# A change to a kernel

A Trainium2 kernel in Tile. Each change is traced through the code before it is run; then its result is given, and at the end why.

## The inputs

From the reference program:

~~~python
D_MODEL = 1024
BATCH = 1
SEQ = 1024
DEPTH = 1
SSM_D_INNER = D_MODEL
SSM_HEAD_DIM = 64
SSM_HEADS = SSM_D_INNER // SSM_HEAD_DIM
SSM_GROUPS = 4
SSM_D_STATE = 128
SSM_CONV = 4
SSM_CHUNK = 128
SSM_CONV_DIM = SSM_D_INNER + 2 * SSM_GROUPS * SSM_D_STATE
SB_HEAD_DIM = 128
SB_HEADS = 4
SB_QBLK = 128
NSA_HEAD_DIM = 64
NSA_Q_HEADS = 8
NSA_KV_HEADS = 2
CMP_STRIDE = 16
CMP_LEN = 2 * CMP_STRIDE
SEL_BLOCK = 64
N_SEL = 8
WINDOW = 512
NSA_QBLK = 32
D_FF = 11 * D_MODEL // 4
FFN_CONV = 3
NORM_EPS = 1e-6
NEG = -1e30
BIG = 1e30
IN_SPLIT_SIZES = (SSM_D_INNER, SSM_CONV_DIM, SSM_HEADS, 3 * SB_HEADS * SB_HEAD_DIM,
                  NSA_Q_HEADS * NSA_HEAD_DIM, 6 * NSA_KV_HEADS * NSA_HEAD_DIM, 3 * NSA_Q_HEADS, 3 * D_MODEL)
D_IN = sum(IN_SPLIT_SIZES)
kernel_name = "hybrid_ssd_stickbreak_nsa_block"
~~~

The reference program's inputs, by name, type and shape:

~~~text
x: float32 [1, 1024, 1024]
pre_mix_norm: float32 [1, 1024]
w_in: float32 [1, 1024, 9000]
ssm_conv_w: float32 [1, 4, 2048]
ssm_conv_b: float32 [1, 2048]
ssm_dt_bias: float32 [1, 16]
ssm_a_log: float32 [1, 16]
ssm_d: float32 [1, 16]
ssm_norm: float32 [1, 1024]
cmp_pos_k: float32 [1, 32, 64]
cmp_w1_k: float32 [1, 2048, 64]
cmp_w2_k: float32 [1, 64, 64]
cmp_pos_v: float32 [1, 32, 64]
cmp_w1_v: float32 [1, 2048, 64]
cmp_w2_v: float32 [1, 64, 64]
w_br_ssm: float32 [1, 1024, 1024]
w_br_sb: float32 [1, 512, 1024]
w_br_nsa: float32 [1, 512, 1024]
w_out: float32 [1, 1024, 1024]
post_mix_norm: float32 [1, 1024]
pre_ffn_norm: float32 [1, 1024]
ffn_w_up: float32 [1, 1024, 5632]
ffn_conv_w: float32 [1, 3, 5632]
ffn_conv_b: float32 [1, 5632]
ffn_w_down: float32 [1, 2816, 1024]
post_ffn_norm: float32 [1, 1024]
~~~

## The kernel

This version passes the check below. Parts that the changes do not touch are left out, as marked.

~~~python
import itertools
from contextlib import ExitStack, nullcontext
import numpy as np
import concourse.bass as bass
import concourse.tile as tile
from concourse import mybir
from concourse._compat import with_exitstack
F32 = mybir.dt.float32
R32 = mybir.dt.float32r
BF = mybir.dt.bfloat16
AF = mybir.ActivationFunctionType
OP = mybir.AluOpType
AX = mybir.AxisListType.X
PSUM = bass.MemoryType.PSUM
DRAM = bass.MemoryType.DRAM
# ... lines 16 to 22 left out
PV_PRE, PV_FFN, PV_SSM, PV_D, PV_CW, PV_CB, PV_FW, PV_FB, PV_PM, PV_PF = np.cumsum(
    [0, 8, 8, 8, 8, 64, 16, 132, 44, 8]).tolist()
PV_N = PV_PF + 8
C_TI, C_MD, C_ME, C_TS, C_NT, C_SM = [128 * i for i in range(6)]
C_N = 7 * 128
SWAP = 32, 127
def consts():
# ... lines 30 to 33 left out
    key[list(SWAP)] = SWAP[::-1]
# ... lines 35 to 63 left out
    bias = b.reshape(2, 4, 8, 128, 64).transpose(0, 2, 3, 1, 4).reshape(16, 128, 256)
# ... lines 65 to 69 left out
    add = np.where(valid, np.where(forced, f(1e30), f(0)), f(NEG)).astype(f)
    fa = np.stack([fac, add], 1).reshape(8, 128, 32).transpose(1, 0, 2).reshape(128, 256)
    some = (p >= 31).astype(f)[:, None]
    return dict(c_tab=tab, c_aug=aug, c_qa=qa.reshape(128, 192), c_bias=np.ascontiguousarray(bias),
                c_fa=np.ascontiguousarray(fa), c_some=some)
def layout(a):
# ... lines 76 to 85 left out
    x = g.pop("x")[0]
# ... lines 87 to 135 left out
DOWN = [(0, 2), (2, 4)]
LAST = [(0, 512), (512, 768), (768, 1024)]
START_GATES = 1
N_GATES = 12
SB_GATES = (12, 14, 16, 18, 22, 24)
SB_LATE = 24
NSA_FILL = (2, 0)
NSA_SLOTS = 9
NSA_LAG = 3
NSA_EARLY = 32
NSA_LEAD = 0
NSA_SWITCH = (10, 1)
# ... lines 148 to 156 stand in the diff
U0_BUFS = 6
U1_BUFS = 2
SNAPS = 6
OSQ = 6
ORDER7 = (1, 2, 6, 7, 5, 4, 3)
N_FIRST = 4
SB_SLO = 1
SB_WLO = 0
O_POOL = (0, 2)
# ... lines 166 to 169 left out
def trunk(ctx: ExitStack, tc: tile.TileContext, A: dict, outT: bass.AP, dbg=None):
    nc = tc.nc
    act = nc.scalar.activation
    V, P = nc.vector, nc.gpsimd
    in_order = [False]
    def pe(f):
        def g(*a, **k):
            i = f(*a, **k)
            return tc.keep_in_program_order(i) if in_order[0] else i
        return g
    mm, tr = pe(nc.tensor.matmul), pe(nc.tensor.transpose)
    def fl(ap):
        return ap.bitcast(F32)
    cp = ctx.enter_context(tc.tile_pool(name="const", reuse_waits="tile", bufs=1))
    dram = ctx.enter_context(tc.tile_pool(name="scratch", reuse_waits="tile", bufs=1, space=DRAM))
    wp = ctx.enter_context(tc.tile_pool(name="w", reuse_waits="tile", bufs=1))
# ... lines 186 to 188 left out
    tp = mixers.enter_context(tc.tile_pool(name="tables", side="right", reuse_waits="tile", bufs=1))
# ... lines 190 to 195 left out
    ident = cp.tile([128, 128], F32, name="ident")
    tri_i = tab[:, C_TI:C_TI + 128]
# ... lines 198 to 200 left out
    def rsqrt_mean(r, v, ps, n):
        act(r, ps, AF.Ln, scale=1.0 / n, bias=eps)
        V.tensor_scalar(v, ps, 1.0 / n, EPS, op0=OP.mult, op1=OP.add)
        act(r, r, AF.Exp, scale=-0.5)
        V.tensor_tensor(v, v, r, op=OP.mult)
        V.scalar_tensor_tensor(v, v, -0.5, r, op0=OP.mult, op1=OP.mult)
        return V.scalar_tensor_tensor(r, v, 1.5, r, op0=OP.add, op1=OP.mult)
    def sigmoid(dst, src):
        act(dst, src, AF.Exp, scale=-1.0)
        act(dst, dst, AF.Ln, bias=1.0)
        act(dst, dst, AF.Exp, scale=-1.0)
    def pvc(base, i, n=1):
        return pv[:, base + i:base + i + n]
    scr = {}
    def scratch(name, shape):
        scr[name] = dram.tile(shape, F32, name=name, tag=name)
        return scr[name]
    y_d = scratch("y_d", [16 * 128, T])
    g_d = scratch("g_d", [24 * 128, T])
    x1_d = scratch("x1_d", [DM, T])
    if dbg is not None:
        dbg.update(scr)
    def load_w(src, n, tiles=None, raw=None):
# ... lines 224 to 229 left out
        for c in range(0, n, w):
            s = slice(c, c + w)
            (V if tiles else P).tensor_tensor(lo[:, s], raw[:, s], fl(hi[:, s]), op=OP.subtract)
        return hi, lo
    def fm_unit(pool, w, rhs, nk, halves=(0, 1)):
        hi, lo = w
        out = []
        for h in halves:
            ps = pool.tile([128, 512], F32, name="dense", tag="dense")
            for k in range(nk):
                s = slice(k * 128, (k + 1) * 128)
                for a, b in ((hi, 0), (hi, 1), (lo, 0)):
                    mm(ps, a[:, s], rhs(k, h)[b], start=k == 0 and a is hi and b == 0, stop=k == nk - 1 and a is lo)
            out.append(ps)
        return out
    def half_unit(pool, w, rhs, nk, h, out):
        ps = pool.tile([128, 512], F32, name="dense", tag="dense")
        out.append(ps)
        hi, lo = w
        for k in range(nk):
            s = slice(k * 128, (k + 1) * 128)
            for a, b in ((hi, 0), (hi, 1), (lo, 0)):
                mm(ps, a[:, s], rhs(k, h)[b], start=k == 0 and a is hi and b == 0, stop=k == nk - 1 and a is lo)
            yield
    def hs(h):
        return slice(h * 512, (h + 1) * 512)
    def conv(o, h, ps, taps, bias, halo):
        n = len(taps) - 1
        act(o, ps, AF.Identity, bias=bias, scale=taps[0])
# ... lines 259 to 264 left out
    st1 = ctx.enter_context(ExitStack())
    hx = ExitStack()
    hp = hx.enter_context(tc.tile_pool(name="hT", reuse_waits="tile", bufs=1))
    h_hi = hp.tile([128, 8, T], R32, name="h_hi")
    h_lo = hp.tile([128, 8, T], R32, name="h_lo")
    psd = st1.enter_context(tc.tile_pool(name="psd", reuse_waits="tile", bufs=2, space=PSUM))
    psa = st1.enter_context(tc.tile_pool(name="psa", reuse_waits="tile", bufs=1, space=PSUM))
    def h_rhs(k, h):
        s = slice(h * 512, (h + 1) * 512)
# ... lines 274 to 281 left out
    def ps_o():
        return ps_("o")
    def ps_b(dt=F32):
# ... lines 285 to 288 left out
    xp = early.enter_context(tc.tile_pool(name="xt", side="right", reuse_waits="tile", bufs=1))
# ... lines 290 to 292 left out
    tmw = start.enter_context(tc.tile_pool(name="tm_w", side="right", reuse_waits="tile", bufs=1))
    n1 = ExitStack()
    n1p = n1.enter_context(tc.tile_pool(name="n1", side="right", reuse_waits="tile", bufs=1))
# ... lines 296 to 350 left out
    def ps_d():
        return psd.tile([128, 512], F32, name="dense", tag="dense")
    def norm(h, ss):
        ps = ps_d()
        for n in range(4):
            mm(ps[:, n:n + 1], ss[:, n * 128:(n + 1) * 128], ones[:, 0:1], start=True, stop=True)
        rt, rq = [n1p.tile([128, 4], F32, name=f"r{n}", bufs=2) for n in "tq"]
        factor.append(rsqrt_mean(rt, ps[:, 4:8], ps[:, 0:4], DM))
        V.tensor_scalar(rq, rt, 0.125, None, op0=OP.mult)
        rb = n1p.tile([128, 4, 128], F32, name="rb")
        act(rb, rt[:, :, None].to_broadcast([128, 4, 128]), AF.Copy)
        r = ps_b()
        for n in range(4):
            tr(r[:, n * 128:(n + 1) * 128], rb[:, n, :], ident)
        return rq, r
# ... lines 366 to 378 left out
        for n, ps in enumerate(itertools.chain(*pss)):
# ... lines 380 to 391 left out
    def unit_steps(u, evict):
        w = load_w(A["wfm"][u], 1024)
        for h in range(2):
            ps, = fm_unit(psd, w, h_rhs, 8, halves=(h,))
            evict(h, ps)
            yield
    def fine_steps(u, evict):
        w = load_w(A["wfm"][u], 1024)
        for h in range(2):
            out = []
            yield from half_unit(psd, w, h_rhs, 8, h, out)
            evict(h, out[0])
    class Fill:
        def __init__(self, *gens):
            self.g = itertools.chain(*gens)
        def take(self, n):
            for _ in itertools.islice(self.g, n):
                pass
# ... lines 410 to 413 left out
    def weights7(wx, src0, src1, n):
        raws = []
        for m, src in enumerate((src0, src1)):
# ... lines 417 to 419 left out
            raws.append(raw)
        a11, a12, a21, a22 = [r[:, s] for r in raws for s in (slice(0, n), slice(n, 2 * n))]
# ... lines 422 to 424 left out
        P.tensor_tensor(wlo, raws[0], fl(whi), op=OP.subtract)
# ... lines 426 to 428 left out
        u3, u1, u2, u4 = [x[:, s] for x in (f31, f24) for s in (slice(0, n), slice(n, 2 * n))]
        P.tensor_tensor(u1, a21, a22, op=OP.add)
        P.tensor_tensor(u2, u1, a11, op=OP.add)
        P.tensor_tensor(u4, u2, a12, op=OP.add)
        act(h24, f24, AF.Copy)
        P.tensor_tensor(l24, f24, fl(h24), op=OP.subtract)
        P.tensor_tensor(u3, a11, a21, op=OP.add)
        act(h31, f31, AF.Copy)
        P.tensor_tensor(l31, f31, fl(h31), op=OP.subtract)
        act(ahi, a22, AF.Copy)
        P.tensor_tensor(alo, a22, fl(ahi), op=OP.subtract)
        lo, up = slice(0, n), slice(n, 2 * n)
        return {1: (whi[:, lo], wlo[:, lo]), 2: (whi[:, up], wlo[:, up]), 3: (h24[:, up], l24[:, up]),
                4: (ahi, alo), 5: (h31[:, up], l31[:, up]), 6: (h24[:, lo], l24[:, lo]), 7: (h31[:, lo], l31[:, lo])}
    def product(ps, w, rhs, q, first):
        hi, lo = w[q]
        for k, b in enumerate(rhs[q]):
            s = slice(k * 128, (k + 1) * 128)
            for n, (x, y) in enumerate(((hi, b[0]), (hi, b[1]), (lo, b[0]))):
                mm(ps, x[:, s], y, start=first and k == 0 and n == 0, stop=k == len(rhs[q]) - 1 and n == 2,
                   skip_group_check=True)
# ... lines 450 to 454 left out
    gp = hx.enter_context(tc.tile_pool(name="gp", reuse_waits="tile", bufs=2))
    def gates(j0, j1, steps=unit_steps):
        for j in range(j0, j1):
            def evict(h, ps):
                e = gp.tile([128, 512], F32, name="gate_e")
                sigmoid(e, ps)
                nc.sync.dma_start(g_d[j * 128:(j + 1) * 128, hs(h)], e)
            yield from steps(U_GATE + j, evict)
    s_d = scratch("s_d", [24 * 128, T])
    def ssm_units():
        wx = early.enter_context(tc.tile_pool(name="wx0", side="right", reuse_waits="tile", bufs=2))
        ev = early.enter_context(tc.tile_pool(name="ev", side="right", reuse_waits="tile", bufs=2))
# ... lines 467 to 485 left out
        for q, m in itertools.product(range(4), (0, 2, 1)):
            u0 = 6 * q + 2 * m
            halos = [ev.tile([128, 4], F32, name="halo", bufs=4) for _ in range(2)]
            def evict(n, h, ps):
                o = ev.tile([128, 512], F32, name="o")
                if m < 2:
                    cu = q * 4 + 2 * m + n
                    conv(o, h, ps, [pvc(PV_CW, 4 * cu + 3 - d) for d in range(4)], pvc(PV_CB, cu), halos[n])
                act(o, o if m < 2 else ps, AF.Silu)
                nc.sync.dma_start(s_d[(u0 + n) * 128:(u0 + n + 1) * 128, hs(h)], o)
            w = weights7(wx, A["wfm"][U_SSM + u0], A["wfm"][U_SSM + u0 + 1], 512)
            x, y, z, v = ps_d(), ps_s(), ps_t(), (ps_o, ps_b)[m % 2]()
# ... lines 498 to 510 left out
            evict(1, 0, v)
            V.tensor_tensor(z, z, s3, op=OP.subtract)
            evict(1, 1, z)
            product(x, w, rhs, 3, False)
            evict(0, 1, x)
    ssm_units()
    tc.keep_in_program_order(nc.scalar.preload_act_table_set(TABLE))
    early.close()
    both = ExitStack()
# ... lines 520 to 529 stand in the diff
    V.tensor_copy(mask_d, tab[:, C_MD:C_MD + 128])
    nsa = ExitStack()
    nsa_stage(nc, tc, nsa, locals())
    nsa.close()
    hd = both.enter_context(tc.tile_pool(name="sb_ssd", side="right", reuse_waits="tile", bufs=2))
    def row_t(dt=F32):
        return hd.tile([128, 512], dt, name="row", bufs=26)
    def ssm_rows(q, ns, row=row_t):
        for n in ns:
            r = []
            for h in range(2):
                r.append(row())
                nc.sync.dma_start(r[h], s_d[(6 * q + n) * 128:(6 * q + n + 1) * 128, hs(h)])
            ssm[q].append(r)
# ... lines 544 to 549 left out
    lop = st2.enter_context(tc.tile_pool(name="lo", reuse_waits="tile", bufs=1))
    third = both.enter_context(tc.tile_pool(name="third", side="right", reuse_waits="tile", bufs=2))
# ... lines 552 to 564 left out
def nsa_stage(nc, tc, es, env):
    E = L(env)
    A, act, V, P, mm, tr, fl = E.A, E.act, E.V, E.P, E.mm, E.tr, E.fl
    ident, ps_s, ps_t, ps_o, ps_b, ps_tb = E.ident, E.ps_s, E.ps_t, E.ps_o, E.ps_b, E.ps_tb
    kp = es.enter_context(tc.tile_pool(name="nsa_k", reuse_waits="tile", bufs=1))
# ... lines 570 to 584 left out
    mask_e = kp.tile([128, 128], BF, name="mask_e")
    V.tensor_copy(mask_e, E.tab[:, C_ME:C_ME + 128])
    start = ExitStack()
    tmw = start.enter_context(tc.tile_pool(name="tm_w2", side="right", reuse_waits="tile", bufs=1))
    early = ExitStack()
    wk = early.enter_context(tc.tile_pool(name="nsa_w", side="right", reuse_waits="tile", bufs=1))
    ks_ = ExitStack()
    kt = ks_.enter_context(tc.tile_pool(name="nsa_kt", side="right", reuse_waits="tile", bufs=1))
# ... lines 593 to 603 left out
    ck = ck_.enter_context(tc.tile_pool(name="cmp", reuse_waits="tile", bufs=1))
    pos = ck.tile([128, 2, 2, 8, 2], F32, name="pos")
    nc.sync.dma_start(pos.rearrange("p s b l q -> p (s b l q)"), A["pos"])
    half = [slice(0, 64), slice(64, 128)]
    for s in range(2):
# ... lines 609 to 614 left out
        def evict(h, ps):
            for b, g, q in itertools.product(range(2), range(2), range(2)):
                V.tensor_tensor(kk[b][half[q], :, g * 64 + h * 32:g * 64 + (h + 1) * 32],
                                ps[half[g]].rearrange("p (c l q) -> p q l c", l=8, q=2)[:, q],
                                pos[half[g], s, b, :, q, None].to_broadcast([64, 8, 32]), op=OP.add)
        for _ in E.unit_steps(E.U_CMP + s, evict):
            pass
        ph = ps_o()
# ... lines 623 to 625 left out
        e = ck.tile([128, 64], F32, name="ce", bufs=2)
        E.sigmoid(e[:127], ph[:127, :64])
        V.tensor_tensor(e[:127], ph[:127, :64], e[:127], op=OP.mult)
        pt = ps_b()
        tr(pt[:64, :127], e[:127], ident[:127, :127])
        ht = ck.tile([64, 2, 2, 64], F32, name="ht", bufs=2)
        V.memset(ht, 0.0)
        for d in range(2):
            V.tensor_copy(ht[:, :, d, 1:64], pt[:64, :128].rearrange("p (g n) -> p g n", g=2)[:, :, :63])
        pk = ps_b()
# ... lines 636 to 641 left out
        for g in range(2):
            dst = (KC if s == 0 else VC)[g]
            P.memset(dst, 0.0)
# ... lines 645 to 647 left out
    kg = es.enter_context(tc.tile_pool(name="nsa_kg", reuse_waits="tile", bufs=1))
# ... lines 649 to 651 left out
    kx = kx_.enter_context(tc.tile_pool(name="nsa_kx", reuse_waits="tile", bufs=1))
# ... lines 653 to 683 left out
    fill = E.Fill(E.gates(START_GATES, N_GATES, E.fine_steps))
# ... lines 685 to 692 left out
    act(da, da, AF.Exp, scale=-1.0)
    act(da, da, AF.Ln, bias=1.0)
# ... lines 695 to 701 left out
    wk = es.enter_context(tc.tile_pool(name="nsa_q", reuse_waits="tile", bufs=2))
# ... lines 703 to 705 left out
    def compressed(g, i):
# ... lines 707 to 717 left out
        ps = pq[:, 256:]
        for a in range(2):
            mm(ps[:, a * 128:(a + 1) * 128], qT[:, a, :], KC[g], start=True, stop=True)
        bias = wk.tile([128, 256], F32, name="cbias")
# ... lines 722 to 724 left out
        V.tensor_tensor(ps, ps, bias, op=OP.add)
# ... lines 726 to 754 left out
        pt = ps_b()
# ... lines 756 to 760 left out
        po = pt[:, 256:]
# ... lines 762 to 782 left out
    def maxima(g, i):
# ... lines 784 to 787 left out
        for h in range(4):
            for a in range(2):
# ... lines 790 to 792 left out
                for n, (c0, c1) in enumerate(parts):
# ... lines 794 to 796 left out
                    last = c1 == hi
# ... lines 798 to 804 left out
                    yield
        pz = ps_t()
        p3 = pz[:, :256].bitcast(BF)
        m = pz[:, 256:264].rearrange("p (h a) -> p h a", a=2)
        V.tensor_reduce(m, mx, axis=AX, op=OP.max)
# ... lines 810 to 813 left out
        for _ in range(MM_LAG):
            yield
        for h in range(4):
            tr(p3[96:128, h * 128:(h + 1) * 128], MM[:, h, :], ident_b)
        V.tensor_copy(Q1[96:128, :], p3[96:128])
    def attend():
        run = []
        def score(g, i, a, kb):
            Q1, Q2, _ = res[g, i]
            pz = ps_s()
            ks = slice(kb * 128, (kb + 1) * 128)
# ... lines 825 to 827 left out
            act(w.rearrange("p h q -> p (h q)"), pz, AF.Exp)
            if kb == i:
                P.affine_select(w, w, pattern=[[0, 4], [1, 128]], compare_op=OP.is_ge, fill=0.0, base=0,
                                channel_multiplier=-1)
            elif a == 1 and kb == i - 4:
                P.affine_select(w, w, pattern=[[0, 4], [-1, 128]], compare_op=OP.is_ge, fill=0.0, base=-1,
# ... lines 834 to 838 left out
            P.tensor_tensor(lo, wf, fl(hi), op=OP.subtract)
            return hi, lo
        def value(w, g, i, a, kb):
            k0 = max(0, i - 4) if a else 0
            if kb == k0:
                po[0] = ps_o()
            hi, lo = w
            mm(po[0][:65], V_hi[:, kb, a, g], hi, start=kb == k0, stop=False)
            mm(po[0][:65], V_lo[:, kb, a, g], hi, start=False, stop=False)
            mm(po[0][:65], V_hi[:, kb, a, g], lo, start=False, stop=kb == i)
            if kb == i:
                oT = wk.tile([128, 512], F32, name="oT", bufs=2)
                act(oT[:65], po[0][:65], AF.Copy)
                later.append((1, lambda: merge(oT, g, i, a)))
        def merge(oT, g, i, a):
            y = res[g, i][2]
            pb = ps_s()
            pbv = pb[:, :4 * 66].rearrange("p (h d) -> p h d", h=4)
            for h in range(4):
                tr(pbv[:, h, 0:65], oT[:65, h * 128:(h + 1) * 128], ident[:65, :65])
# ... lines 859 to 861 left out
            V.tensor_tensor(pbv[:, :, 0:64], pbv[:, :, 0:64], f[:, :, None].to_broadcast([128, 4, 64]), op=OP.mult)
            V.tensor_tensor(y, y, pbv[:, :, 0:64], op=OP.add)
            if a == 1:
                later.append((2, lambda: finish(g, i, y)))
        def finish(g, i, y):
            pt = ps_s()
            yf = y.rearrange("p h d -> p (h d)")
            for a in range(2):
                tr(pt[:, a * 128:(a + 1) * 128], yf[:, a * 128:(a + 1) * 128], ident)
            yT = wk.tile([128, 2, 128], F32, name="yT", bufs=1)
            act(yT.rearrange("p a b -> p (a b)"), pt[:, :256], AF.Copy)
            r0 = (12 + 2 * g) * 128
            nc.sync.dma_start(E.y_d[r0:r0 + 256, i * 128:(i + 1) * 128].rearrange("(a p) q -> p a q", p=128), yT)
        po, later, wait = [None], [], []
        while True:
            b = yield
            now = [f for n, f in later if n == 0]
            later[:] = [(n - 1, f) for n, f in later if n > 0]
            wait.append(b and (score(*b), *b))
            for f in now:
                f()
            b = yield
            if len(wait) > NSA_LAG:
                b = wait.pop(0)
# ... lines 886 to 889 left out
    E.in_order[0] = True
    att = attend()
    next(att)
    for n in range(-2, 17):
# ... lines 894 to 904 left out
        blocks = [None] * lead + [next(it) if (m + 1) * nb // cnt > m * nb // cnt else None for m in range(cnt)]
# ... lines 906 to 908 left out
        for m, b in enumerate(blocks):
# ... lines 910 to 914 left out
            idle = next(ga, 0) == 0
            ready = n != 7 or m >= NSA_SWITCH[0]
            if ready:
                idle = next(gb, 0) == 0 and idle
            fill.take(NSA_FILL[0] if b is None else NSA_FILL[1] + idle)
            next(att)
            if ready:
                next(gb, 0)
        for _ in itertools.chain(ga, gb):
            pass
    df = E.dta.rearrange("p c h -> p (c h)")
    ps = ps_b()
# ... lines 927 to 942 stand in the diff
    E = L(env)
# ... lines 944 to 950 stand in the diff
        def ev_q(c, ps):
            act(q_hi[c], ps, AF.Copy, scale=SB_SCALE)
            V.scalar_tensor_tensor(q_lo[c], ps, SB_SCALE, fl(q_hi[c]), op0=OP.mult, op1=OP.subtract)
        def ev_k(c, ps):
            act(k_hi[c], ps, AF.Copy)
            V.tensor_tensor(k_lo[c], ps, fl(k_hi[c]), op=OP.subtract)
            hi, lo, src = [x.rearrange("p (t k) -> p t k", k=128) for x in (k_hi[c], k_lo[c], ps)]
            for m, n in (SWAP, SWAP[::-1]):
                act(hi[:, :, m], src[:, :, n], AF.Copy)
                V.tensor_tensor(lo[:, :, m], src[:, :, n], fl(hi[:, :, m]), op=OP.subtract)
        def ev_v(c, ps):
# ... lines 962 to 965 left out
                act(vs[:, :, m], src[:, :, n], AF.Copy)
            pt = E.psd.tile([128, 512], F32, name="dense", tag="dense")
            for j in range(4):
                s = slice(j * 128, (j + 1) * 128)
                tr(pt[:, s], vT[:, s], ident)
            act(v_hi[c], pt, AF.Copy)
            V.tensor_tensor(v_lo[c], pt, fl(v_hi[c]), op=OP.subtract)
        for n, ev in enumerate((ev_q, ev_k, ev_v)):
# ... lines 974 to 980 stand in the diff
        def cols(kb):
            j = kb - 4 * c
            return j, min(max(j, 0) * 128, 256), slice(kb % 4 * 128, (kb % 4 + 1) * 128)
        def strict(x, kb):
            j, c0, _ = cols(kb)
            if j >= 0:
                dg = slice(c0, (j + 1) * 128)
                V.tensor_tensor(x[:, dg], x[:, dg], E.sb_mask[:, 256 - (dg.stop - c0):], op=OP.min)
        def score(kb):
# ... lines 990 to 997 left out
            act(a[:, c0:], a[:, c0:], AF.Exp)
            act(a[:, c0:], a[:, c0:], AF.Ln, bias=1.0)
# ... lines 1000 to 1003 left out
            st[kb] = pz, a, z
        def carry(kb):
            _, c0, _ = cols(kb)
            pz, a, _ = st[kb]
            if kb < top:
                b0 = cols(kb + 1)[1]
                row = a[SWAP[0]:SWAP[0] + 1, b0:]
                V.tensor_tensor(row, row, st[kb + 1][0][0:1, b0:], op=OP.subtract)
            s_hi = tl("s_hi", R32)
            s_lo = tl("s_lo", R32)
            act(s_hi[:, c0:], a[:, c0:], AF.Copy)
            (P if SB_SLO else V).tensor_tensor(s_lo[:, c0:], a[:, c0:], fl(s_hi[:, c0:]), op=OP.subtract)
            mm(pz[:, c0:], E.neg_tri_r, s_hi[:, c0:], start=True, stop=False)
            mm(pz[:, c0:], E.neg_tri_r, s_lo[:, c0:], start=False, stop=True)
        def value(kb):
            _, c0, ks = cols(kb)
            pz, _, z = st[kb]
            V.tensor_tensor(z[:, c0:], z[:, c0:], pz[:, c0:], op=OP.add)
            act(z[:, c0:], z[:, c0:], AF.Exp)
            strict(z, kb)
            w_hi = tl("w_hi", R32)
            w_lo = tl("w_lo", R32)
            act(w_hi[:, c0:], z[:, c0:], AF.Copy)
            (P if SB_WLO else V).tensor_tensor(w_lo[:, c0:], z[:, c0:], fl(w_hi[:, c0:]), op=OP.subtract)
            for n, (l, r) in enumerate(((v_hi, w_hi), (v_lo, w_hi), (v_hi, w_lo))):
                last[0] = mm(po[:, c0:], l[kb // 4][:, ks], r[:, c0:], start=kb == top and n == 0, stop=kb == 0 and n == 2,
                   skip_group_check=True)
        for n in range(top + 3):
            for f, m in ((carry, n - 1), (value, n - 2), (score, n)):
# ... lines 1033 to 1039 stand in the diff
        gens = [chain(h, 1, ps_s, ps_o, *qkv), chain(h, 0, ps_t, ps_b, *qkv)]
        n = m = i = 0
        while gens:
            for x in list(gens):
                if len(gens) == 2 and x is gens[1] and n % 2:
                    continue
                if next(x, 0) == 0:
                    gens.remove(x)
                m += SB_FILL[h]
                fill.take(int(m))
                m -= int(m)
                i += 1
                if late and i > SB_LATE:
                    with tc.issue_after(last[0].ins):
                        late.take(2)
            n += 1
    last = [None]
    st = [[] for _ in range(4)]
    E.Fill(project(0, st[0])).rest()
    cut = SB_GATES
    for h in range(4):
        more = [project(h + 1, st[h + 1])] if h < 3 else []
        if h == 3:
            E.ssm_rows(0, range(6))
        fill = E.Fill(*more, E.gates(cut[h], cut[h + 1], E.fine_steps))
        late = E.Fill(E.gates(cut[4], cut[5], E.fine_steps)) if h == 3 else None
        attend(h, fill, late, *st[h])
        fill.rest()
    with tc.issue_after(last[0].ins):
        late.rest()
def ssd_stage(nc, tc, es, env):
    E = L(env)
    A, act, V, P, mm, tr, fl = E.A, E.act, E.V, E.P, E.mm, E.tr, E.fl
# ... lines 1073 to 1143 stand in the diff
            r = wk.tile([128, 4], F32, name="r")
# ... lines 1145 to 1172 stand in the diff
            hi, lo = [yb.tile([128, T], R32, name=f"y{n}{k}") for n in ("hi", "lo")]
            nc.sync.dma_start(fl(lo), E.y_d[(k0 + k) * 128:(k0 + k + 1) * 128, :])
            act(hi, fl(lo), AF.Copy)
            V.tensor_tensor(lo, fl(lo), fl(hi), op=OP.subtract)
            out.append([(hi[:, E.hs(h)], lo[:, E.hs(h)]) for h in range(2)])
        return out
    class Bank:
        def tile(self, *a, **k):
            return ps_s()
    def branch(br, k0, src, ys):
        ys = ys or rows(k0)
        ahead = [E.load_w(A[src][0], 512)]
        for j in range(8):
            w = ahead.pop()
            if j < 7:
                ahead.append(E.load_w(A[src][j + 1], 512))
            for h in range(2):
                e = E.row_t()
                nc.sync.dma_start(e, E.g_d[(br * 8 + j) * 128:(br * 8 + j + 1) * 128, E.hs(h)])
                out = []
                yield from E.half_unit(Bank(), w, lambda k, h: ys[k][h], 4, h, out)
                if br == 2:
                    d = E.part[h, j] = E.lo_t(F32)
                    V.tensor_tensor(d, out[0], e, op=OP.mult)
                else:
                    V.tensor_tensor(e, out[0], e, op=OP.mult)
                    P.tensor_tensor(E.part[h, j], E.part[h, j], e, op=OP.add)
    held = E.ssm
    gens = [None] * 4
    E.ssm_rows(1, range(4), E.third_t)
# ... lines 1203 to 1222 stand in the diff
    A, act, V, P, mm, tr, fl, pvc = E.A, E.act, E.V, E.P, E.mm, E.tr, E.fl, E.pvc
    load_w, fm_unit = E.load_w, E.fm_unit
    mp = es.enter_context(tc.tile_pool(name="hi", reuse_waits="tile", bufs=1))
    def hi_t(dt=R32):
        return mp.tile([128, 512], dt, name="hi", bufs=16)
    lo_t = E.lo_t
    mix, h2 = {}, {}
    hs = E.hs
    br = ExitStack()
    bt = br.enter_context(tc.tile_pool(name="br", reuse_waits="tile", bufs=2))
    E.st1.close()
    psd = es.enter_context(tc.tile_pool(name="psd2", reuse_waits="tile", bufs=6, space=PSUM))
    psn = es.enter_context(tc.tile_pool(name="psn", reuse_waits="tile", bufs=2, space=PSUM))
    for j0 in range(0, 8, 2):
        two = []
        for j in (j0, j0 + 1):
# ... lines 1239 to 1241 left out
            two.append((j, w, e))
        for h in range(2):
            for j, w, e in two:
                ps, = fm_unit(psd, w, lambda k, h: E.ys[k, h], 8, halves=(h,))
                b = e[:, hs(h)]
                V.tensor_tensor(b, ps, b, op=OP.mult)
                P.tensor_tensor(b, E.part[h, j], b, op=OP.add)
# ... lines 1249 to 1254 left out
    up_ = es.enter_context(tc.tile_pool(name="up", side="right", reuse_waits="tile", bufs=U_BUFS))
    op2 = es.enter_context(tc.tile_pool(name="o", reuse_waits="tile", bufs=1))
# ... lines 1257 to 1259 left out
    ow = op.enter_context(tc.tile_pool(name="ow", reuse_waits="tile", bufs=2))
    rows, w_o = [], {}
    for h in range(2):
        o = [x_t(F32) for _ in range(8)]
        rows.append(o)
        def sumsq(sums, src, eng=V):
            sq = ow.tile([128, 512], F32, name="osq", bufs=OSQ)
            act(sq, src, AF.Square)
            if sums[0] is None:
                sums[0] = sq
            else:
                eng.tensor_tensor(sums[0], sums[0], sq, op=OP.add)
        def sum_up(sqs, n):
            mm(sums[0], E.ones, sqs[n], start=n == 0, stop=n == 7, skip_group_check=True)
        def rstd(*sums):
            ps = psn.tile([128, 512], F32, name="psn", tag="psn")
            for n, (ss,) in enumerate(sums):
                mm(ps, E.ones, ss, start=n == 0, stop=n == len(sums) - 1)
            return factor(ps, ss)
        def factor(ps, ss):
            V.tensor_scalar(ss, ps, 1.0 / DM, EPS, op0=OP.mult, op1=OP.add)
            act(ps, ps, AF.Ln, scale=1.0 / DM, bias=E.eps)
            act(ps, ps, AF.Exp, scale=-0.5)
# ... lines 1283 to 1294 left out
        ss, st = [None], [None]
        sums, sqs = [], []
        if h == 1:
            sums.append(psn.tile([128, 512], F32, name="psn", tag="psn"))
        for j in range(8):
            x = ow.tile([128, 512], F32, name="ox", bufs=8)
            nc.sync.dma_start(x, A["xT"][j * 128:(j + 1) * 128, hs(h)])
            V.scalar_tensor_tensor(o[j], o[j], pvc(PV_PM, j), r, op0=OP.mult, op1=OP.mult)
            e = P if j in O_POOL else V
            e.tensor_tensor(o[j], o[j], x, op=OP.add)
            if h == 0:
                sumsq(st if j in O_POOL else ss, o[j], e)
            else:
                sq = ow.tile([128, 512], F32, name="osq", bufs=OSQ)
                act(sq, o[j], AF.Square)
                sqs.append(sq)
                sum_up(sqs, j)
            nc.sync.dma_start(E.x1_d[j * 128:(j + 1) * 128, hs(h)], o[j])
        r = rstd(ss, st) if h == 0 else factor(sums[0], ow.tile([128, 512], F32, name="osq", bufs=OSQ))
        for j in range(9):
            if j < 8:
                i = V.scalar_tensor_tensor(o[j], o[j], pvc(PV_FFN, j), r, op0=OP.mult, op1=OP.mult)
# ... lines 1317 to 1319 left out
            if j > 0:
                hi, lo = h2[h, j - 1]
                if j - 1 in H_POOL:
                    P.tensor_tensor(lo, o[j - 1], fl(hi), op=OP.subtract)
# ... lines 1324 to 1327 left out
    wx = wx_.enter_context(tc.tile_pool(name="wx", reuse_waits="tile", bufs=2))
    fw = es.enter_context(tc.tile_pool(name="ffn", side="right", reuse_waits="tile", bufs=1))
    def bank():
# ... lines 1331 to 1335 left out
    m_d = E.scratch("m_d", [NFF * 128, T])
    m7_d = E.scratch("m7_d", [4 * len(DOWN7) // 2 * 7 * 128, 512])
    def conv(u, h, ps, st):
        s = u % 2
        if h == 0:
            st["halo", s] = halos[:, 4 * (u % 16):4 * (u % 16) + 4]
        st[s, h] = up_.tile([128, 512], F32, name=f"u{s}", bufs=(U0_BUFS, U1_BUFS)[s])
        E.conv(st[s, h], h, ps, [pvc(PV_FW, 3 * u + 2 - d) for d in range(3)], pvc(PV_FB, u), st["halo", s])
        if s == 0:
            act(ps, st[0, h], AF.Gelu_apprx_tanh)
# ... lines 1346 to 1369 left out
    later = []
    def combine(p, b11, b12, b21, b22):
# ... lines 1372 to 1377 left out
        def two():
# ... lines 1379 to 1394 left out
    def up_pair(f, rhs, between=None):
        st = {}
# ... lines 1397 to 1402 left out
        V.tensor_tensor(y, y, s1, op=OP.add)
# ... lines 1404 to 1410 left out
        V.tensor_tensor(s2, z, s2, op=OP.subtract)
# ... lines 1412 to 1414 left out
        V.tensor_tensor(v, v, s2, op=OP.add)
        conv(2 * f + 1, 0, v, st)
        V.tensor_tensor(z, z, s3, op=OP.subtract)
# ... lines 1418 to 1457 left out
        V.tensor_tensor(lo, whole, fl(hi), op=OP.subtract)
# ... lines 1459 to 1473 left out
    def down7(c, sets, w0=None):
        def product2(ps, q, n, first):
            hi, lo = w[q]
            for k in range(2):
                s = slice((2 * n + k) * 128, (2 * n + k + 1) * 128)
                b = sets[k][q]
                for m, (x, y) in enumerate(((hi, b[0]), (hi, b[1]), (lo, b[0]))):
                    mm(ps, x[:, s], y, start=first and k == 0 and m == 0, stop=k == 1 and m == 2,
                       skip_group_check=True)
# ... lines 1483 to 1526 left out
    last = len(DOWN) - 1
    f0, nf = DOWN[last]
    ms = [[None, None] for _ in range(nf)]
    ws = []
    def w_split(j, place):
        ws.append(load_w(A[f"wdn{last}"][j], 512, place, up_.tile([128, 512], F32, name="snap", bufs=SNAPS)))
    for k in range(nf):
        ms[k][0] = m_split(f0 + k, 0)
# ... lines 1535 to 1537 left out
        ms[k][1] = m_split(f0 + k, 1)
# ... lines 1539 to 1541 left out
    x1p = es.enter_context(tc.tile_pool(name="x1", reuse_waits="tile", bufs=1))
# ... lines 1543 to 1547 left out
    def norm_rows(ss, W):
        n = W // 128
        ps, r = [psn.tile([128, 512], F32, name="psn", tag="psn") for _ in range(2)]
# ... lines 1551 to 1554 left out
        rb = up_.tile([128, 512], F32, name="u1", bufs=U1_BUFS)
# ... lines 1556 to 1560 left out
        ps = ps[:, :W]
        v = up_.tile([128, 512], F32, name="u1", bufs=U1_BUFS)[:, :W]
        act(v, ps, AF.Identity, scale=1.0 / DM, bias=E.eps)
        act(ps, ps, AF.Ln, scale=1.0 / DM, bias=E.eps)
        act(ps, ps, AF.Exp, scale=-0.5)
        V.tensor_tensor(v, v, ps, op=OP.mult)
        V.scalar_tensor_tensor(v, v, -0.5, ps, op0=OP.mult, op1=OP.mult)
        V.scalar_tensor_tensor(ps, v, 1.5, ps, op0=OP.add, op1=OP.mult)
        return ps
    def start_norm(h, s, ss, norm):
        W = s.stop - s.start
# ... lines 1572 to 1578 left out
    for s0, s1 in LAST:
        h = s0 // 512
        s = slice(s0 - h * 512, s1 - h * 512)
        W = s1 - s0
# ... lines 1583 to 1617 left out
def kernel(**inputs):
# ... lines 1619 to 1623 left out
    A = {k: nc.dram_tensor("in_" + k, v.shape, mybir.dt.from_np(v.dtype), kind="ExternalInput").ap()
# ... lines 1625 to 1630 left out
~~~

## The check

Each version is built for the chip and then run in the instruction-level simulator with its race detector on. The run must end, and the outputs must be finite and agree with the reference within bounds. A version can fail by a data race, a semaphore race, a deadlock, NaN or inf, wrong values, a read of memory that it has not written, or a refusal by the build. The simulator fills memory that was never written with NaN and refuses most reads of bytes that still belong to an earlier tile. Tile gives a tile its slot at its first write; tiles of one tag take their slots in the order in which the code first writes them, while other ready work may be reordered; a deadlock over slots is found when the kernel is built.

## Change 1, to the kernel above

~~~diff
--- before.py
+++ after.py
@@ -148,9 +148,9 @@
 MM_LAG = 3
 SB_FILL = (2.2, 2.2, 2.2, 2)
 SSD_AT = (0, 1, 8, 9)
-SSD_LEAD = 2
-SSD_FILL = 3
-DEC_BUFS = 4
+SSD_FROM = 2
+SSD_FILL = 2, 1, 1
+SSD_LATE = 0, 0
 X_BUFS = 36
 W_BUFS = (3, 4, 4)
 U_BUFS = 4
@@ -520,10 +520,13 @@
     keep = both.enter_context(tc.tile_pool(name="keep", side="right", reuse_waits="tile", bufs=1))
     dte = keep.tile([128, 2, 8, 16], F32, name="dte")
     dta = keep.tile([128, 8, 16], F32, name="dta")
-    acu = keep.tile([128, 8, 16], F32, name="acu")
+    nac = keep.tile([128, 8, 16], F32, name="nac")
     eac = keep.tile([128, 8, 16], F32, name="eac")
     eend = keep.tile([128, 8, 16], F32, name="eend")
-    ac_d = scratch("ac_d", [8, 16, 128])
+    ac_d = dram.tile([3, 8, 16, 128], BF, name="ac_d", tag="ac_d")
+    sel = keep.tile([24, 8], BF, name="sel")
+    V.tensor_tensor(sel, ident[0:24, 0:8], ident[0:24, 8:16], op=OP.add)
+    V.tensor_tensor(sel, sel, ident[0:24, 16:24], op=OP.add)
     ident_b = keep.tile([128, 128], BF, name="ident_b")
     V.tensor_copy(ident_b, ident)
     mask_d = keep.tile([128, 128], BF, name="mask_d")
@@ -927,16 +930,21 @@
     for n, lhs in enumerate((E.tri_i, E.ones, E.tab[:, C_TS:C_TS + 128])):
         mm(ps[:, n * 128:(n + 1) * 128], lhs, df, start=True, stop=True)
     fc = "p c h -> p (c h)"
-    act(E.acu.rearrange(fc), ps[:, :128], AF.Copy)
+    act(E.nac.rearrange(fc), ps[:, :128], AF.Copy, scale=-1.0)
     act(E.eac.rearrange(fc), ps[:, :128], AF.Exp)
     act(E.eend.rearrange(fc), ps[:, 128:256], AF.Exp)
     te = E.dte[:, 1].rearrange(fc)
     act(te, ps[:, 256:384], AF.Exp)
     V.tensor_tensor(te, te, E.dte[:, 0].rearrange(fc), op=OP.mult)
-    tr(ps[:, 384:512], E.acu.rearrange(fc), ident)
+    tr(ps[:, 384:512], E.nac.rearrange(fc), ident)
     ac = wk.tile([128, 128], F32, name="ac", bufs=1)
     act(ac, ps[:, 384:512], AF.Copy, scale=-1.0)
-    nc.sync.dma_start(E.ac_d.rearrange("c h t -> (c h) t"), ac)
+    for n in range(3):
+        b = wk.tile([128, 128], BF, name="ab", bufs=3)
+        act(b, ac, AF.Copy)
+        nc.sync.dma_start(E.ac_d[n].rearrange("c h t -> (c h) t"), b)
+        if n < 2:
+            V.tensor_tensor(ac, ac, b, op=OP.subtract)
     E.in_order[0] = False
     fill.rest()
 def sb_stage(nc, tc, es, env):
@@ -944,7 +952,7 @@
     A, act, V, P, mm, tr, fl = E.A, E.act, E.V, E.P, E.mm, E.tr, E.fl
     ident, ps_s, ps_t, ps_o, ps_b = E.ident, E.ps_s, E.ps_t, E.ps_o, E.ps_b
     row_t = E.row_t
-    wk = es.enter_context(tc.tile_pool(name="sb_w", reuse_waits="tile", bufs=2))
+    wks = [es.enter_context(tc.tile_pool(name=f"sb_w{c}", reuse_waits="tile", bufs=2)) for c in range(2)]
     def project(h, res):
         res.extend([row_t(R32) for _ in range(2)] for _ in range(6))
         q_hi, q_lo, k_hi, k_lo, v_hi, v_lo = res
@@ -974,7 +982,7 @@
             yield from E.fine_steps(E.U_SB + 3 * h + n, ev)
     def chain(h, c, ps_z, ps_out, q_hi, q_lo, k_hi, k_lo, v_hi, v_lo):
         def tl(nm, dt=F32, bufs=None):
-            return wk.tile([128, 512], dt, name=nm, tag=f"{nm}{c}", bufs=bufs)
+            return wks[c].tile([128, 512], dt, name=nm, bufs=bufs)
         po = ps_out()
         top = 4 * c + 3
         st = {}
@@ -1033,7 +1041,7 @@
                 if 0 <= m <= top:
                     f(top - m)
                     yield
-        y = wk.tile([128, 512], F32, name="ysb", bufs=2)
+        y = wks[1].tile([128, 512], F32, name="ysb", bufs=2)
         act(y, po, AF.Copy)
         nc.sync.dma_start(E.y_d[(8 + h) * 128:(9 + h) * 128, c * 512:(c + 1) * 512], y)
     def attend(h, fill, late, *qkv):
@@ -1073,71 +1081,68 @@
     ident, ps_s, ps_t, ps_o, ps_b, pvc = E.ident, E.ps_s, E.ps_t, E.ps_o, E.ps_b, E.pvc
     wk = es.enter_context(tc.tile_pool(name="ssd_w", reuse_waits="tile", bufs=2))
     yb = es.enter_context(tc.tile_pool(name="ssd_y", reuse_waits="tile", bufs=1))
-    marks = []
     def scan(q, x0, x1, B, C):
         xs = x0, x1
         state = wk.tile([128, 4, 64], F32, name="state")
-        bank_b, bank_o = (E.ps_d, E.ps_d) if q % 2 else (ps_b, ps_o)
         sf = state.rearrange("p h d -> p (h d)")
         hs = slice(4 * q, 4 * q + 4)
-        def decay(c):
-            d = wk.tile([128, 4, 128], F32, name="dec", bufs=DEC_BUFS)
-            nc.sync.dma_start(d, E.ac_d[c:c + 1, hs, :].to_broadcast([128, 4, 128]))
-            return d
+        ac = wk.tile([24, 512], BF, name="ac")
+        nc.sync.dma_start(ac, E.ac_d[:, :, hs, :].rearrange("a c h t -> (a c) (h t)"))
         def front(c):
             h, cs = c // 4, slice(c % 4 * 128, (c % 4 + 1) * 128)
-            dec = ahead.pop(0)
+            pseg = E.ps_d()
+            mm(pseg, E.sel[:, c:c + 1].to_broadcast([24, 128]), ac, start=True, stop=True)
+            dec = wk.tile([128, 4, 128], F32, name="dec", bufs=3)
+            for n in range(4):
+                act(dec[:, n], pseg[:, n * 128:(n + 1) * 128], AF.Exp, bias=E.nac[:, c, 4 * q + n:4 * q + n + 1])
+            ce = None
+            if c > 0:
+                ce = wk.tile([128, 4, 128], F32, name="ce", bufs=3)
+                act(ce.rearrange("p h t -> p (h t)"), pseg, AF.Exp)
+                P.tensor_tensor(ce, ce, C[h][:, None, cs].to_broadcast([128, 4, 128]), op=OP.mult)
             pt = ps_t()
             for n in range(2):
                 tr(pt[:, n * 128:(n + 1) * 128], xs[n][h][:, cs], ident)
             tr(pt[:, 256:384], B[h][:, cs], ident)
             mm(pt[:, 384:512], B[h][:, cs], C[h][:, cs], start=True, stop=True)
-            for n in range(4):
-                act(dec[:, n], dec[:, n], AF.Relu, bias=E.acu[:, c, 4 * q + n:4 * q + n + 1])
-            df = dec.rearrange("p h t -> p (h t)")
-            act(df, df, AF.Exp, scale=-1.0)
-            xd = wk.tile([128, 2, 4, 64], F32, name="xd", bufs=4)
+            Bc = wk.tile([128, 2, 128], F32, name="Bc", bufs=3)
+            V.tensor_tensor(Bc[:, 1], pt[:, 384:512], E.tri_i, op=OP.mult)
+            act(Bc[:, 0], pt[:, 256:384], AF.Copy)
+            xd = wk.tile([128, 2, 4, 64], F32, name="xd", bufs=3)
             V.tensor_tensor(xd, pt[:, None, :256].rearrange("p a (h d) -> p a h d", h=4).to_broadcast([128, 2, 4, 64]),
                             E.dte[:, :, c, hs, None].to_broadcast([128, 2, 4, 64]), op=OP.mult)
-            Bc = wk.tile([128, 2, 128], F32, name="Bc", bufs=4)
-            V.tensor_tensor(Bc[:, 1], pt[:, 384:512], E.tri_i, op=OP.mult)
-            act(Bc[:, 0], pt[:, 256:384], AF.Copy)
-            P.tensor_tensor(dec, dec, Bc[:, 1:2, :].to_broadcast([128, 4, 128]), op=OP.mult)
-            return c, h, cs, xd, dec, Bc
-        def back(c, h, cs, xd, W, Bc):
-            pb = bank_b()
+            V.scalar_tensor_tensor(dec, dec, 1.0, Bc[:, 1:2, :].to_broadcast([128, 4, 128]), op0=OP.min, op1=OP.mult)
+            return c, h, cs, xd, dec, ce, Bc
+        def carry(c, h, cs, xd, W, ce, Bc):
+            bank = (ps_o if q % 2 else ps_b)()
+            po = [bank[(n % 2) * 64:(n % 2 + 1) * 64, (n // 2) * 128:(n // 2 + 1) * 128] for n in range(4)]
             if c > 0:
-                mm(pb[:, :256], C[h][:, cs], sf, start=True, stop=True)
-                yi = wk.tile([128, 4, 64], F32, name="yi")
-                V.tensor_tensor(yi, pb[:, :256].rearrange("p (h d) -> p h d", h=4),
-                                E.eac[:, c, hs, None].to_broadcast([128, 4, 64]), op=OP.mult)
+                for n in range(4):
+                    mm(po[n], state[:, n, :], ce[:, n, :], start=n < 2, stop=False, skip_group_check=True)
             if c < 7:
-                pst = pb[:, 256:512]
-                mm(pst, Bc[:, 0, :], xd[:, 1].rearrange("p h d -> p (h d)"), start=True, stop=True)
+                pst = bank[:, 256:512]
+                mm(pst, Bc[:, 0, :], xd[:, 1].rearrange("p h d -> p (h d)"), start=c == 0, stop=True,
+                   skip_group_check=True)
                 if c == 0:
                     V.tensor_copy(sf, pst)
                 else:
                     P.tensor_tensor(state, state, E.eend[:, c, hs, None].to_broadcast([128, 4, 64]), op=OP.mult)
                     V.tensor_tensor(sf, sf, pst, op=OP.add)
-            po = bank_o()
+            return bank, po
+        def back(bank, po, c, h, cs, xd, W, ce, Bc):
             for n in range(4):
-                o = po[(n % 2) * 64:(n % 2 + 1) * 64, (n // 2) * 128:(n // 2 + 1) * 128]
-                last = mm(o, xd[:, 0, n, :], W[:, n, :], start=n < 2, stop=c == 0, skip_group_check=True)
-            if c > 0:
-                yf = yi.rearrange("p h d -> p (h d)")
-                for n in range(2):
-                    ns = slice(n * 128, (n + 1) * 128)
-                    last = mm(po[:, ns], yf[:, ns], ident, start=False, stop=True, skip_group_check=True)
-            marks.append(last)
+                mm(po[n], xd[:, 0, n, :], W[:, n, :], start=False, stop=True, skip_group_check=True)
             for n in range(2):
                 x = xs[n][h][:, cs]
-                V.scalar_tensor_tensor(x, x, pvc(PV_D, 2 * q + n), po[:, n * 128:(n + 1) * 128],
+                V.scalar_tensor_tensor(x, x, pvc(PV_D, 2 * q + n), bank[:, n * 128:(n + 1) * 128],
                                        op0=OP.mult, op1=OP.add)
         def norm(h):
             zs = [z[h] for z in held[q][4:]]
             for n, z in enumerate(zs):
                 P.tensor_tensor(xs[n][h], xs[n][h], z, op=OP.mult)
                 act(z, xs[n][h], AF.Square)
+            later.append([SSD_LATE[0], sums, h, zs])
+        def sums(h, zs):
             ps = ps_t()
             for m, n in itertools.product(range(4), range(2)):
                 mm(ps[:, m:m + 1], zs[n][:, m * 128:(m + 1) * 128], E.ones[:, 0:1], start=n == 0, stop=n == 1)
@@ -1145,28 +1150,44 @@
             E.rsqrt_mean(r, ps[:, 4:8], ps[:, 0:4], 256)
             rb = zs[0]
             act(rb.rearrange("p (n t) -> p n t", t=128), r[:, :, None].to_broadcast([128, 4, 128]), AF.Copy)
+            later.append([SSD_LATE[1], out, h, zs, ps])
+        def out(h, zs, ps):
             for m in range(4):
                 ms = slice(m * 128, (m + 1) * 128)
-                tr(ps[:, ms], rb[:, ms], ident)
+                tr(ps[:, ms], zs[0][:, ms], ident)
             for n, z in enumerate(zs):
                 V.scalar_tensor_tensor(z, xs[n][h], pvc(PV_SSM, 2 * q + n), ps, op0=OP.mult, op1=OP.mult)
                 hi, lo = [(E.third_t if q % 2 else E.row_t)(R32) for _ in range(2)]
                 act(hi, z, AF.Copy)
                 V.tensor_tensor(lo, z, fl(hi), op=OP.subtract)
                 E.ys[2 * q + n, h] = hi, lo
-        ahead = [decay(0), decay(1)]
+            if h == 1 and q < 2:
+                E.ssm_rows(q + 2, (4, 5))
+        later = []
         st = front(0)
         yield
         for c in range(8):
             new = front(c + 1) if c < 7 else None
-            back(*st)
-            if c < 6:
-                ahead.append(decay(c + 2))
-            if c == 4:
-                norm(0)
+            yield
+            two = carry(*st)
+            yield
+            back(*two, *st)
+            if c % 4 == 3:
+                norm(c // 4)
             yield
             st = new
-        norm(1)
+            for x in list(later):
+                x[0] -= 1
+                if x[0] < 0:
+                    later.remove(x)
+                    x[1](*x[2:])
+        while later:
+            yield
+            for x in list(later):
+                x[0] -= 1
+                if x[0] < 0:
+                    later.remove(x)
+                    x[1](*x[2:])
     def rows(k0):
         out = []
         for k in range(4):
@@ -1203,20 +1224,25 @@
     y_nsa = rows(12)
     E.ssm_rows(1, (4, 5))
     fill = E.Fill(branch(2, 12, "wb_nsa", y_nsa), branch(1, 8, "wb_sb", None))
-    for n in range(SSD_AT[-1] + 12):
+    E.in_order[0] = True
+    n = 0
+    while n == 0 or any(gens):
         if n == 6:
             E.ssm_rows(2, range(4))
         if n == 7:
             E.ssm_rows(3, range(4), E.third_t)
         for q, at in enumerate(SSD_AT):
-            if n >= at:
-                if n == at:
-                    gens[q] = scan(q, *held[q][:4])
-                if next(gens[q], 0) == 0 and q < 2 and len(held[q + 2]) < 6:
-                    E.ssm_rows(q + 2, (4, 5))
-                if n < at + 9:
-                    with tc.issue_after(marks[-SSD_LEAD].ins) if len(marks) >= SSD_LEAD else nullcontext():
-                        fill.take(SSD_FILL)
+            if n == at:
+                gens[q] = scan(q, *held[q][:4])
+            if gens[q]:
+                for m in range(3 if n > at else 1):
+                    if next(gens[q], 0) == 0:
+                        gens[q] = None
+                        break
+                    if n >= SSD_FROM:
+                        fill.take(SSD_FILL[m])
+        n += 1
+    E.in_order[0] = False
     fill.rest()
 def tail_stage(nc, tc, es, env):
     E = L(env)
~~~

### Trace

1. Hunks in order.
 - Constants: `SSD_LEAD` and `DEC_BUFS` go; `SSD_FROM = 2`, `SSD_FILL = 2, 1, 1`, `SSD_LATE = 0, 0` come.
 - Trunk: `acu` becomes `nac`; `ac_d` becomes a bf16 DRAM tile [3,8,16,128]; new `sel` [24,8] bf16.
 - NSA end: negated copy, three bf16 pieces through tag `ab` (3 slots), three DMAs.
 - SB: pool `sb_w` is split into `sb_w0` and `sb_w1`; `ysb` goes to the second.
 - Scan: `ac`, `pseg` in a dense bank, `dec`, `ce`, `Bc`, `xd` with 3 slots; `carry` and `back` share one bank; `yi` and `marks` go; `norm` is split into `norm`, `sums`, `out` through `later`.
 - Driver: PE in program order, three steps per generator per `n`.

2. `sel`. The sum of `ident[0:24, 0:8]`, `[8:16]`, `[16:24]` gives 1 at row p, column c where p mod 8 = c. `ac_d[:, :, hs, :]` as `(a c) (h t)` has row a*8+c with uniform stride 2048 elements, and 512 contiguous columns. So `sel[:, c:c+1]` picks rows c, 8+c, 16+c, the three pieces of chunk c. The product is [128,512] fp32, one bank, both operands bf16, K=24. The stationary has step 0; the Trainium skill's fast-load range, -1,023 to 1,024, includes 0. `ident` already feeds `ident_b` there.

3. Sign and precision. `nac` = -acu; its transpose with `scale=-1.0` gives +acu[t]. Piece n is rounded to `b`, then `ac - b` leaves the rest; three pieces carry about 24 bits. `pseg` + `nac` = acu[t] - acu[s] with s on partitions. The old text gave exp(-relu(acu[s]-acu[t])), the same as min(exp(.), 1). DMAs are bf16 to bf16, so no cast on the sync queue.

4. Does the exponent overflow where t < s? acu decreases, so exp(acu[t]-acu[s]) can grow there, and the old Relu prevented it. If it became inf, `op0=OP.min` with 1.0 gives 1, then the mult by `Bc[:, 1]`, zero there through `tri_i`, gives 0. No inf times 0 arises because min comes first. Whether an intermediate inf occurs depends on dt and A in omitted lines. It cannot reach `back`; a residual risk only if intermediate values are policed.

5. `ce`. Each `pseg` row holds acu[t]; after Exp it is multiplied by C[d,t]. GpSimd touches only SBUF here. `mm(po[n], state[:, n, :], ce[:, n, :])` gives [64,128], head dim by t. Head n lands at partitions (n%2)*64, columns (n//2)*128, where the old transposed `yi` put it. The decay that `eac` supplied is inside `ce`.

6. Written bits in the shared bank.
 - c=0: `pst` with start=True covers 128 partitions and clears all four quadrants' bits. `back` with start=False finds columns 0-255 clear and overwrites.
 - c=3: n=0 clears quadrants 0-1, n=1 clears 2-3; n=2 and n=3 overwrite at columns 128-255. `pst` with start=False finds 256-511 clear and overwrites. `back` adds on 0-255.
 - c=7: no `pst`; same for `po`.
 By the skill's PSUM page a start clears the whole bank for its quadrants; no start comes after another head's data in those quadrants. VectorE's read of `pst` against the next TensorE write of that bank is serialized by Tile's bank tracking.

7. `state`. Written first at c=0 by `V.tensor_copy`, read first at c=1. In `carry` the `ce` product reads the old state before GpSimd scales it. The order matches the recurrence.

8. Generator timing. Start at n=at runs `front(0)`. At n=at+1+c the three steps are front(c+1), carry(c), back(c). For q=0, c=7 is at n=8; at n=9, m=0 runs `sums`, m=1 runs `out` and the generator ends. `any(gens)` stays true through n=9 because q=1, 2, 3 are live. `None == 0` is False, so a yield is not mistaken for the end. `SSD_FILL[m]` sees m 0 to 2 only.

9. Three-slot tags with PE pinned. At n=2, q=0 holds st(1) and new(2), q=1 holds st(0): 3 for `dec`, `xd`, `Bc`. At n=8, q=0 ends at 0, q=1 peaks at 2 and drops to 1, q=2 adds 1. At n=9 q=3 starts with at most 1 other. Never 4. `ce` is read last in `carry`, so no more. `ac` and `state` have 2 slots: q=2's `ac` at n=8 follows q=0's last `front(7)` at n=7; q=2's state at n=9 follows q=0's carry(7) at n=8.

10. PSUM. Opening `carry` and `back` of one scan have only `fill.take` between them, and fill uses `ps_s`; so `ps_o` or `ps_b` is never wanted twice. `pseg` ends within `front`. `sums` holds a `ps_t` bank until `out`: q=0 from n=5 to n=6, and q=1's starts at n=6 after q=0's `out`. One held plus one transient `pt` makes 2. The bank count is in omitted lines, but the SB chain on `ps_t` keeps pz(n-1) and pz(n) live together, so two exist.

11. Row slots (26). `out` for q=0, h=0 now follows `ssm_rows(2, range(4))` at n=6. Live then: ssm0 12 less B, C of half 0 = 10; z rows of q=1 4; ssm2 8; one gate tile 1; total 23. In `out`, x frees before `hi` is written: 22, 24, z frees 23, then 22, 24, 23. At n=9: 19, peak 20, then +4 = 23. At n=10: two z free, 21, +4 = 25. At n=14: 23, peak 24. All within 26.

12. Tag of `third_t` (its count is left out). New: at n=7, 6 + 8 = 14, then 13, 15, 14, 16. Old: at n=10 it held 4 results, 2 x, 8 of ssm3 = 14, and peaked at 16 the same way. New n=10, n=15 and n=18 also peak at 16. So the passing count suffices.

13. `norm` now runs after back(3). Fronts 0 to 3 have read half 0 and back(3) has written its last chunk; front(4) reads half 1. z for q=2 is loaded at n=9, used at n=12. `tr` of `zs[0]` comes before it is overwritten in `out`. `list(later)` is a copy, so `out` waits one round.

14. Space. ssd_w old: 2+8+8+4+2 = 24 KiB; new: 2+2+6+6+3+6 = 25 KiB, plus `r` in both. nsa_q gains 768 bytes, keep 32. The full total cannot be formed. SB pools sum as before; tags become names, two slots each.

15. PE order. Steps 9 to 12 show that plain program order always finds slots, so the pin adds no cycle; the lost `issue_after` edges only steered scheduling, data dependences stay tracked.

16. Weighing. No certain fault found. The riskiest new access is `back` adding with start=False into the bank shared with `pst`; it closes on `start=n < 2` and `start=c == 0`. Remaining doubts are an intermediate inf in `dec`, 1 KiB of space, and the step-0 stationary. The forecast is a pass.

Verdict before the run: it passes the check (chance of passing: 79 in 100).

### Result

The version produced NaN or inf.

~~~text
NonfiniteError: dt.float32@dense_12830_set+256:[[512, 128], [1, 128]]_acted has 85 nonfinite elements, 0.518798828125%
~~~

## Trying a fix

Step 4 left this as a residual risk. `dense_12830` at +256 is `pseg` for `n` = 2 of the four per-head Exp calls; 85 of its 128 by 128 results (0.5188%) overflow before `OP.min`. The exponent must be capped at zero before Exp, for all four heads.

~~~diff
--- before.py
+++ after.py
@@ -1094,6 +1094,9 @@
             mm(pseg, E.sel[:, c:c + 1].to_broadcast([24, 128]), ac, start=True, stop=True)
             dec = wk.tile([128, 4, 128], F32, name="dec", bufs=3)
-            for n in range(4):
-                act(dec[:, n], pseg[:, n * 128:(n + 1) * 128], AF.Exp, bias=E.nac[:, c, 4 * q + n:4 * q + n + 1])
+            V.tensor_tensor(dec, pseg.rearrange("p (h t) -> p h t", h=4),
+                            E.nac[:, c, hs, None].to_broadcast([128, 4, 128]), op=OP.add)
+            df = dec.rearrange("p h t -> p (h t)")
+            V.tensor_scalar(df, df, 0.0, None, op0=OP.min)
+            act(df, df, AF.Exp)
             ce = None
             if c > 0:
~~~

Exp now sees only values at or below zero, so `dec` stays within 0 and 1; the kept `OP.min` with 1.0 is then redundant. Entries with t at or after s keep their value. No tile or byte is added, and `pseg` is still released inside `front`. The `ce` Exp takes the falling sum, also at most zero. What remains is a fault hidden behind the overflow, such as the shared bank of `carry` and `back`, whose bits steps 6 and 7 follow. Chance of passing: 87 in 100.

The patched version passed the check.

The run bears out the cause: with the exponent capped before Exp, the message is gone and the check passes; the patched version was not run on a chip. The patch cures the overflow for all four heads. It gives up the bias fused into the four Exp calls for a VectorE add and min on `dec`, and leaves the later `OP.min` with 1.0 redundant. That the argument of `ce` is at most zero, and that the cap leaves the entries with t at or after s as they were, rests on left-out lines, which set the sign of `dta`. The bits of the shared bank are followed by step 6 alone; step 7 follows `state`.

## Why change 1 failed

The deciding rule is the check's own: a version fails by "NaN or inf", and that holds for an activation's output, not only for the kernel's outputs. Before the change, `AF.Relu` with bias `E.acu` kept every argument at or above zero, so the `AF.Exp` with `scale=-1.0` stayed at or below 1.

On a chip (not run) the result would likely be unharmed: inf, or a large saturated value, becomes 1 under min and then meets a zero. The Trainium skill's ScalarE page gives exp of +Inf as +Inf.

The trace in hindsight. Step 4 reached the line and misjudged it: "It cannot reach `back`; a residual risk only if intermediate values are policed." The check's list names "NaN or inf" among the failures, beside the demand that the outputs be finite, and does not limit it to the outputs. Step 3's equality holds for the final values; it says nothing of the intermediate, which is unbounded in the new form.

The size of dt times A is unprinted; a mean step of about 0.7 over 127 positions passes 88.7, near where fp32 exp overflows. The removed clamp was the warning to weigh against that.

Step 16 then ranked the accumulation bank first and listed the inf as a leftover doubt. The 24 against 25 KiB of step 14 recount correctly. The patched version keeps the shared bank, `sel`, the three slots and the PE order, and passes with them.

To carry over. When a change replaces a clamp before `Exp` by a `min` after it, evaluate the exponential over the masked elements too. Under a check that rejects inf on the way, a later min or zero mask does not protect the activation's own output.
